# A change to a kernel

A Trainium2 kernel in raw Bass. Each change is traced through the code before it is run; then its result is given, and at the end why.

## The inputs

From the reference program:

~~~python
D_MODEL = 2048
BATCH = 1
SEQ = 256
DEPTH = 1
N_HEADS = 8
N_KV_HEADS = 2
HEAD_DIM = 128
ATTN_WIDTH = N_HEADS * HEAD_DIM
KV_WIDTH = N_KV_HEADS * HEAD_DIM
ROPE_THETA = 500000.0
ROPE_FRACTION = 4
IDX_HEADS = 16
IDX_DIM = 64
TOPK_MAX = 256
Q_BLOCK = 128
POOL_GROUPS = 4
POOL_WINDOWS = (2, 4, 8, 16)
POOL_WIDTH = D_MODEL - ATTN_WIDTH
POOL_GROUP_DIM = POOL_WIDTH // POOL_GROUPS
MIX_WIDTH = ATTN_WIDTH + POOL_WIDTH
N_EXPERT_GROUPS = 4
EXPERTS_PER_GROUP = 8
N_EXPERTS = N_EXPERT_GROUPS * EXPERTS_PER_GROUP
EXPERT_TOPK = 2
D_EXPERT = 512
NORM_EPS = 1e-6
PROJ_SPLITS = (ATTN_WIDTH, KV_WIDTH, KV_WIDTH, IDX_HEADS * IDX_DIM, IDX_DIM, IDX_HEADS, POOL_WIDTH)
PROJ_WIDTH = sum(PROJ_SPLITS)
DEPTH_2 = 2
BLOCK = 128
LRU_WIDTH = 1024
LRU_BLOCKS = 8
LRU_BLOCK_DIM = LRU_WIDTH // LRU_BLOCKS
CONV_WIDTH = 4
LRU_C = 8.0
SWA_Q_HEADS = 16
SWA_KV_HEADS = 2
SWA_HEAD_DIM = 64
SWA_GROUP = SWA_Q_HEADS // SWA_KV_HEADS
SWA_WIDTH = SWA_Q_HEADS * SWA_HEAD_DIM
WINDOW = 128
def setup_inputs(seed=0):
    out = dict(first_inputs(seed))
    for name, value in second_inputs(seed + 1).items():
        if name != "x":
            out[name + "_2"] = value
    return out
def setup_inputs(seed=0):
    import zlib
    import numpy as np
    out = dict(_drawn_inputs(seed))
    spreads = {}
    factors = {'norm1_g': 5.511,
     'q_norm_g': 8.0,
     'k_norm_g': 8.0,
     'pool_scale': 5.719,
     'norm2_g': 3.677,
     'l0_gate_x_b_2': 64.0,
     'l0_gate_a_b_2': 64.0,
     'l0_sinks_2': 7.796,
     'l1_q_norm_2': 8.0,
     'l1_kv_norm_2': 8.0,
     'l1_lambda_q1_2': 21.667,
     'l1_lambda_q2_2': 17.362,
     'l1_subln_2': 36.375,
     'l0_conv_b_2': 3.555}
    for name, (base, spread) in spreads.items():
        noise = np.random.default_rng([zlib.crc32(name.encode()), seed]).standard_normal(out[name].shape)
        drawn = base * np.exp(spread * noise) if base else spread * noise
        out[name] = __import__('jax').numpy.asarray(drawn.astype(out[name].dtype))
    for name, factor in factors.items():
        out[name] = (out[name] * factor).astype(out[name].dtype)
    return out
~~~

## The kernel

This version passes the check below. Parts that the changes do not touch are left out, as marked.

~~~python
from contextlib import ExitStack
import numpy as np
import concourse.bass as bass
from concourse import mybir
ALU = mybir.AluOpType
ACT = mybir.ActivationFunctionType
AX = mybir.AxisListType
F32 = mybir.dt.float32
F32R = mybir.dt.float32r
I32 = mybir.dt.int32
P = 128
D = 2048
S = 256
NT = S // P
KD = D // P
EPS = 1e-6
UNIT = 2048
HALF = UNIT // 2
LAND = (9, 7)
PARTS = 4
SLOTS = 12
NEG = -1.0e38
TAKEN = -3.0e38
N_EXPERTS, N_GROUPS, PER_GROUP, DE = 32, 4, 8, 512
CAP = 32
MAX_TILES = 2 * S // CAP + N_EXPERTS - 1
LAMBDA_INIT = 0.8 - 0.6 * float(np.exp(-0.3))
LRU_C = 8.0
POOL_WINDOWS = (2, 4, 8, 16)
COLS = {}
def _cols():
    at = 0
    for name, n in (("c", 16), ("b_ada", 96), ("norm1_g", 16), ("q_norm_g", 1), ("k_norm_g", 1),
                    ("pool_scale", 8), ("norm2_g", 16), ("gain0", 16), ("gain1", 16), ("gain_f", 16),
                    ("conv_w", 32), ("conv_b", 8), ("gx_b", 8), ("ga_b", 8), ("lam", 8),
                    ("q_norm", 6), ("kv_norm", 4), ("subln", 1), ("sinks", 16), ("dl", 256)):
        COLS[name] = (at, n)
        at += n
    return at
NCOLS = _cols()
CONST = {}
def _const_cols():
    at = 0
    for name, n in (("ident", 128), ("tri", 128), ("rot1", 128), ("rot2", 128), ("rot3", 128),
                    ("cos1", 256), ("sin1", 256), ("cos2", 256), ("sin2", 256), ("cos3", 256),
                    ("sin3", 256), ("causal", 512), ("band", 256), ("icount", 64), ("slot", 128),
                    ("group", 4), ("rev", 8), ("tile", 48), ("cap", 8)):
        CONST[name] = (at, n)
        at += n
    return at
NCONST = _const_cols()
def constants():
    t = np.zeros((P, NCONST), np.float32)
    def put(name, a):
        lo, n = CONST[name]
        t[:, lo:lo + n] = np.asarray(a, np.float32).reshape(P, n)
# ... lines 57 to 62 left out
        rot = np.zeros((P, P))
# ... lines 64 to 85 left out
    put("slot", np.broadcast_to(np.tile(np.arange(CAP), P // CAP)[None], (P, P)))
    put("group", (p[:, None] // CAP) == np.arange(P // CAP)[None])
    put("rev", np.broadcast_to(np.arange(8, 0, -1)[None], (P, 8)))
    put("tile", np.broadcast_to(np.arange(48)[None], (P, 48)))
    put("cap", np.broadcast_to(CAP * np.arange(8)[None], (P, 8)))
    return t
class Order:
    def __init__(self):
        self.steps = {"pe": [], "act": [], "dve": []}
        self.at = {"pe": {}, "act": {}, "dve": {}}
        self.units = []
        self.pieces = []
        self.pieces_of = {}
        self.freed_by = []
        self.halves = []
        self.halves_of = {}
        self.last_use = {}
        self.acc = []
        self.misc = []
        self.early = []
        self.lagged = []
        self.ahead = []
    def add(self, engine, *step):
        assert step not in self.at[engine], step
        self.steps[engine].append(step)
        self.at[engine][step] = len(self.steps[engine])
    def piece(self, key, h, floats, engine, *step):
        if h == 0:
            self.units.append(key)
        self.pieces_of.setdefault(key, []).append(len(self.pieces))
        self.pieces.append((self.units.index(key), h * floats, floats))
        self.freed_by.append((engine, step))
    def will_split_mix(self, name):
        self.ahead += [((name, n), h) for h in range(2) for n in range(2)]
        self.will_split([(name, n) for n in range(2, KD)])
    def will_split(self, keys):
        self.ahead += [(key, h) for key in keys for h in range(2)]
    def load(self, n=1):
        for key, h in self.ahead[:n]:
            q = len(self.halves)
            self.halves.append(len(self.pieces))
            self.halves_of.setdefault(key, []).append(q)
            self.piece(key, h, 6 * P if key[0] == "uq" else HALF, "dve", "lo", q)
            self.add("act", "hi", q)
            self.add("dve", "lo", q)
        del self.ahead[:n]
    def tick(self):
        now, self.lagged = self.lagged, []
        for n, what, x in now:
            if n > 1:
                self.lagged.append((n - 1, what, x))
            else:
                what(x)
    def drain(self):
        while self.lagged:
            self.tick()
    def mix_head(self, name, *groups):
        for n in range(2):
            self.add("pe", "part", (name, n), 0)
            self.last_use[self.halves_of[name, n][0]] = ("part", (name, n), 0)
            self.load()
            self.tick()
        self.drain()
        self.split_mix(name, *groups)
        self.misc.append(("ssum", name))
    def proj(self, x, halves=None, post=None, loads=1, between=None, first=0):
        if halves is None:
            keys = [(*x, 0), (*x, 1)] if x[0] in PAIRS else [x]
            halves = [q for key in keys for q in self.halves_of[key]]
        for i, q in enumerate(halves):
            if i < first:
                continue
            step = ("proj", x) if i == len(halves) - 1 else ("part", x, i)
            self.add("pe", *step)
            self.last_use[q] = step
            if i < len(halves) - 1:
                self.load()
                if between:
                    between()
        self.acc.append(("proj", x))
        self.add("act", "evac", x)
        if x[0] == "wi":
            self.add("pe", "wiT")
            self.misc.append(("wiT",))
            self.add("dve", "wi")
        if post == "res":
            self.add("dve", "res", x)
            self.add("act", "sq", x)
        self.load(loads)
        if between:
            between()
        self.tick()
        if post == "nr":
            self.lagged.append((1, self.norm_head, x))
            self.lagged.append((2, self.norm_tail, x))
            self.lagged.append((3, self.rotate, x))
        if post == "r":
            self.lagged.append((1, self.rotate, x))
        if post == "res":
            self.lagged.append((1, self.add_squares, x))
    def add_squares(self, x):
        if x[1]:
            self.add("dve", "sqsum", x)
        if x[1] == KD - 1:
            self.sum_squares(x)
    def sum_squares(self, x):
        self.add("pe", "ss", x)
    def norm_input(self, name):
        self.add("dve", "ssum", name)
        self.add("act", "sqrtn", name)
        self.add("dve", "rstd", name)
        self.add("dve", "scaled", name, 0)
        for g in range(4):
            if g < 3:
                self.add("dve", "scaled", name, g + 1)
            for c in range(4 * g, 4 * g + 4):
                self.add("act", "hh", name, c)
                self.add("dve", "hl", name, c)
    def split_mix(self, name, *groups):
        for c in groups:
            self.add("act", "mh", name, c)
            self.add("dve", "ml", name, c)
    def norm_head(self, x):
        self.add("pe", "nrm", x)
        self.misc.append(("nrm", x))
        self.add("dve", "nrm", x)
    def norm_tail(self, x):
        self.add("act", "sqrt", x)
        self.add("dve", "qn", x)
    def rotate(self, x):
        self.add("pe", "rot", x)
        (self.early if x[0] in ("k", "ki", "qi", "q") else self.misc).append(("rot", x))
        self.add("dve", "rot", x)
    def job(self, j):
        self.add("pe", "S", j)
        self.add("dve", "soft", j)
        self.lagged.append((1, self.exponents, j))
        self.lagged.append((2, self.scale, j))
        self.lagged.append((3, self.turn, j))
        self.lagged.append((4, self.values, j))
    def exponents(self, j):
        self.add("act", "exp", j)
    def scale(self, j):
        self.add("dve", "scale", j)
    def turn(self, j):
        self.add("pe", "T", j)
        self.add("act", "pt", j)
    def values(self, j):
        self.add("pe", "O", j)
        self.add("dve", "out", j)
ADA_RATE = 0.85
PAIRS = ("v", "bv", "dv")
def order_a():
    o = Order()
    o.add("dve", "setup")
    o.add("act", "silu_c")
    o.add("dve", "spread_c")
    def ada_t(b):
        o.add("pe", "adaT", b)
        o.add("dve", "adaT", b)
    def ada(b, q):
        if q == 1 and ("adaT", b - 1) not in o.at["pe"] and b:
            ada_t(b - 1)
        for h in range(2):
            o.piece(("ada", b, q), h, HALF, "pe", "ada", b, q)
        o.add("pe", "ada", b, q)
        if q == 3:
            o.add("act", "evac", ("ada", b))
    o.add("dve", "softplus0")
    o.add("act", "softplus1")
# ... lines 256 to 258 left out
    for b in range(8):
        for q in range(4):
            ada(b, q)
        if b == 2:
            o.add("act", "sqx")
# ... lines 264 to 273 left out
    o.will_split([("p", n) for n in range(8)])
    o.will_split_mix("wo")
    o.load(2)
    o.add("dve", "h1")
    for c in range(KD + 1):
        if c < KD:
            o.add("dve", "h", "x", c)
            o.add("act", "hh", "x", c)
        if c:
            o.add("dve", "hl", "x", c - 1)
    o.load(2)
    left = [(b, q) for b in range(8, 24) for q in range(4)]
    owed = [0.0]
    def between():
        owed[0] += ADA_RATE
        while owed[0] >= 1 and left:
            owed[0] -= 1
            b, q = left.pop(0)
            ada(b, q)
    idx = [(qt, c) for qt in range(2) for c in range(8)]
    for x, post in rest:
        o.proj(x, post=post, between=between)
        if x[0] == "q":
            for _ in range(2):
                i = idx.pop(0)
                o.add("pe", "idx", i)
                o.acc.append(("idx", i))
                o.add("act", "evac", ("idx", i))
                o.add("dve", "idx", i)
    while len(left) % 4:
        ada(*left.pop(0))
    done = 24 - len(left) // 4
    ada_t(done - 1)
    o.add("dve", "topk", 0)
    o.proj(("p", 0))
    o.proj(("p", 1))
    o.job(0)
    o.proj(("p", 2))
    o.add("dve", "pool", 0)
    o.proj(("p", 3))
    o.job(1)
    o.add("dve", "pool", 1)
    o.proj(("p", 4))
    o.add("dve", "topk", 1)
    o.proj(("p", 5))
    o.job(2)
    o.proj(("p", 6))
    o.add("dve", "pool", 2)
    o.tick()
    o.proj(("p", 7))
    o.job(3)
    o.add("dve", "pool", 3)
    o.tick()
    o.tick()
    for g in range(4):
        for dc in range(2):
            o.add("pe", "pmm", (g, dc))
            o.acc.append(("pmm", (g, dc)))
            o.add("act", "evac", ("pmm", (g, dc)))
    o.split_mix("wo", 2, 3, 0)
    o.mix_head("wo", 1)
    for n in range(KD):
        o.proj(("wo", n), post="res", between=between, first=int(n < 2))
    while left:
        ada(*left.pop(0))
    ada_t(23)
    o.add("dve", "cols")
    o.drain()
    o.add("dve", "ssum", "wo")
    o.add("act", "sqrtn", "wo")
    o.add("dve", "rstd", "wo")
    o.acc.append(("router",))
    for c in range(KD):
        o.add("dve", "h2", c)
        o.add("act", "h2", c)
# ... lines 349 to 395 left out
    def lru_gates(p):
        for n in (2 * p, 2 * p + 1):
            o.add("pe", "lgate", n)
            if n % 2:
                o.acc.append(("lgate", n))
            o.add("act", "evac", ("lgate", n))
            o.add("dve", "lruA", n)
    def lru_decay(p):
        o.add("act", "lruB", p)
        o.add("dve", "lruC", p)
    def lru_scan(p):
        o.add("act", "lruD", p)
        for n in (2 * p, 2 * p + 1):
            o.add("dve", "lruE", n)
# ... lines 410 to 458 left out
    def dkz(p):
        o.add("dve", "dkz", p)
    def dnorm_squares(p):
        o.add("act", "dsq", p)
    def dnorm_sums(p):
        o.add("pe", "dn", p)
        o.misc.append(("dn", p))
        o.add("dve", "dn", p)
    def dnorm_apply(p):
        o.add("act", "dsqrt", p)
        o.add("dve", "dfin", p)
# ... lines 470 to 484 left out
    def q_up(u):
        for h, c in enumerate((2 * u, 2 * u + 1)):
            o.proj(("qn", c) if c < 8 else ("qr", c - 8), halves=[o.halves_of["uq", u][h]],
                   post=None if c < 8 else "r")
    def kv_up(u):
        for c in (2 * u, 2 * u + 1):
            o.proj(("kn", c), halves=[o.halves_of["ukv", u][0]], loads=c % 2)
        o.proj(("vm", u), halves=[o.halves_of["ukv", u][1]])
# ... lines 493 to 523 left out
A = order_a()
BC = order_bc()
def program(nc, t):
    with ExitStack() as ctx:
        def sb(name, shape, dt=F32):
            return ctx.enter_context(nc.sbuf_tensor(name, shape, dt))
        def sem(name):
            return ctx.enter_context(nc.semaphore(name))
        X = sb("X", [P, KD, S])
# ... lines 533 to 535 left out
        SB = sb("SB", [P, 2, 4, S])
        PTS = sb("PTS", [P, NT, 4, P])
        ones = sb("ones", [P, P])
        ada = sb("ada", [P, 96])
# ... lines 540 to 546 left out
        def inside(name, shape, dt, kib):
            return nc.alloc_sbuf_tensor_at(name, shape, dt, offset=arena_at + 1024 * kib)
        WH = inside("WH", [P, PARTS, HALF], F32R, 0)
        WL = inside("WL", [P, PARTS, HALF], F32R, 4 * PARTS)
        HH = inside("HH", [P, KD, S], F32R, 8 * PARTS)
        HL = inside("HL", [P, KD, S], F32R, 8 * PARTS + KD)
# ... lines 553 to 556 left out
        def W(a, n=1):
            if a >= 68:
                return high_a[:, a - 68:a - 68 + n, :]
            if a >= 48:
                return high_bc[:, a - 48:a - 48 + n, :]
            assert a + n <= 48
            return low[:, a:a + n, :]
        def K(name, lo=0, n=None):
            at, size = CONST[name]
            return cst[:, at + lo:at + lo + (size - lo if n is None else n)]
        def C(name, lo=0, n=None):
            at, size = COLS[name]
            return col[:, at + lo:at + lo + (size - lo if n is None else n)]
        acc = [ctx.enter_context(nc.psum_tensor(f"acc{i}", [P, 512], F32)) for i in range(2)]
        psS = ctx.enter_context(nc.psum_tensor("psS", [P, 4, S], F32))
        psT = ctx.enter_context(nc.psum_tensor("psT", [P, NT, 4, P], F32))
        psO = ctx.enter_context(nc.psum_tensor("psO", [P, 4, P], F32))
        psM = ctx.enter_context(nc.psum_tensor("psM", [P, 512], F32))
        bankS = [psS[:, 0:2, :].rearrange("p a b -> p (a b)"), psS[:, 2:4, :].rearrange("p a b -> p (a b)")]
        bankT = [psT[:, n, :, :].rearrange("p a b -> p (a b)") for n in range(2)]
        bankO = psO[:, :, :].rearrange("p a b -> p (a b)")
# ... lines 578 to 581 left out
        done = [{e: sem(f"{e}_done{k}") for e in ("pe", "act", "dve")} for k in range(2)]
# ... lines 583 to 589 left out
        MIX = 0
# ... lines 591 to 600 left out
        PW = W(aPW, 8).rearrange("p a s -> p (a s)").rearrange("p (g k d) -> p g k d", g=4, k=2)
        GW = W(bGW, 8).rearrange("p a s -> p (a s)").rearrange("p (w n d) -> p w n d", w=2, n=8)
        WR = W(aWR, 3).rearrange("p a s -> p (a s)")[:, 0:KD * 36].rearrange("p (k n) -> p k n", n=36)
        AD = W(aAD, 2).rearrange("p a s -> p (a s)")
# ... lines 605 to 607 left out
        lamn, wi, top = small[:, 49:50], small[:, 64:96], small[:, 96:112]
# ... lines 609 to 615 left out
        SG = scr[:, 0:64].rearrange("p (t c) -> p t c", t=NT)
        SG2 = scr[:, 64:128].rearrange("p (t c) -> p t c", t=NT)
        J = scr[:, 128:256]
        SWA_ = scr[:, 256:512].rearrange("p (t c) -> p t c", t=NT)
        H1T = scr[:, 512:640].rearrange("p (c m) -> p c m", m=CAP)
        H3T = scr[:, 640:768].rearrange("p (c m) -> p c m", m=CAP)
        AT = scr[:, 768:896].rearrange("p (c m) -> p c m", m=CAP)
        SL1 = scr[:, 896:1024].rearrange("p (c m) -> p c m", m=CAP)
        ident = K("ident")
        def jobs_of(o):
            return [s[1] for s in o.steps["pe"] if s[0] == "S"]
        def keys_of(j):
            return P * ((j[-1] if isinstance(j, tuple) else j // 2) + 1)
        def qt_of(j):
            return j[-1] if isinstance(j, tuple) else j // 2
        def rot_of(x):
            return {"k": "rot1", "q": "rot1", "ki": "rot2", "qi": "rot2"}.get(x[0], "rot3")
        def rot_chunk(x):
            at = {"k": aK, "q": aQ, "ki": aKR, "qi": aQI, "kr": dKX, "qr": cQR}[x[0]]
            return W(at + x[1])[:, 0, :]
        def scaled_at(c):
            return 60 + c % 8
        def pooled(g):
            return W(aPR + 2 * g, 2)
        rt = W(68, 12).rearrange("p a s -> p (a s)")
        RTS = W(aKR).rearrange("p a s -> p (a s)")
        LG = rt[:, 0:72].rearrange("p (t n) -> p t n", t=NT)
# ... lines 643 to 647 left out
        MM = rt[:, 448:512].rearrange("p (t n) -> p t n", t=NT)
# ... lines 649 to 655 left out
        def M_of(tt):
            return MM[:, tt, :]
        block = ctx.enter_context(nc.Block())
        @block.sync
        def _(sp):
            sp.dma_start(col[:, :], t["cols"]).then_inc(table_in, 16)
            sp.dma_start(cst[:, 0:P], t["const"][:, 0:P]).then_inc(table_in, 16)
            def stream(k, o, src, tiles=None):
                for p, (u, lo, floats) in enumerate(o.pieces):
                    slot = p % LAND[k]
                    if p >= LAND[k]:
                        engine, step = o.freed_by[p - LAND[k]]
                        sp.wait_ge(done[k][engine], o.at[engine][step])
                    sp.dma_start(land[k][:, slot, 0:floats], src[u, :, lo:lo + floats]).then_inc(unit_in[k][slot], 16)
                    if k == 0 and p == LAND[0] - 1:
                        sp.dma_start(X[:, :, :], t["xT"]).then_inc(x_in, 16)
                    if o.units[u] == ("ada", 7, 3) and lo:
                        sp.dma_start(cst[:, P:NCONST], t["const"][:, P:NCONST]).then_inc(rest_in, 16)
                    if o.units[u] == ("bs", 0) and lo:
                        sp.wait_ge(moe["y_added"], tiles * 8 + 10)
                        sp.dma_start(GW.rearrange("p w n d -> p (w n d)"), t["w_gates"]).then_inc(aux_in, 16)
                    if o.units[u] == ("wo", 1) and lo:
                        sp.dma_start(WR.rearrange("p k n -> p (k n)"), t["w_route"]).then_inc(aux_in, 16)
                        sp.wait_ge(done[0]["pe"], A.at["pe"][("S", 3)])
                        sp.dma_start(PW.rearrange("p g k d -> p (g k d)"), t["w_pool"]).then_inc(aux_in, 16)
            stream(0, A, t["stream_a"])
            sp.wait_ge(done[0]["pe"], A.at["pe"][("proj", ("wo", KD - 1))])
            for s in range(SLOTS):
                sp.dma_start(ring[:, s, :], (t["w1"], t["w3"], t["w2"])[s // 4][0, s % 4, :, :]).then_inc(tile_in[s], 16)
            sp.wait_ge(done[0]["dve"], A.at["dve"][("place",)])
            sp.wait_ge(done[0]["act"], len(A.steps["act"]))
            sp.wait_ge(done[0]["pe"], len(A.steps["pe"]))
            tiles = sp.value_load(sti[0:1, 48:49], min_val=1, max_val=MAX_TILES)
            with sp.Fori(1, tiles) as i:
                e = sp.value_load(sti[0:1, bass.ds(i, 1)], min_val=0, max_val=N_EXPERTS - 1)
                for s in range(SLOTS):
                    sp.wait_ge(moe["w_used"], i * SLOTS + (s + 1 - SLOTS))
                    src = (t["w1"], t["w3"], t["w2"])[s // 4]
                    sp.dma_start(ring[:, s, :],
                                 src[bass.ds(e, 1), s % 4, :, :].rearrange("e p n -> (e p) n")).then_inc(tile_in[s], 16)
            sp.wait_ge(moe["w_used"], tiles * SLOTS)
            stream(1, BC, t["stream_bc"], tiles)
            for g in range(4):
                sp.wait_ge(done[1]["dve"], BC.at["dve"][("final", g)])
                sp.dma_start(t["out"][:, 4 * g:4 * g + 4, :], W(MIX + 4 * g, 4)).then_inc(out_done, 16)
            sp.wait_ge(out_done, 64)
        @block.tensor
        def _(pe):
            def needs(k, engine, o, *step):
                pe.wait_ge(done[k][engine], o.at[engine][step])
            def landed(k, o, p):
                pe.wait_ge(unit_in[k][p % LAND[k]], 16 * (p // LAND[k] + 1))
                return land[k][:, p % LAND[k], :]
            def attention(k, o, kind, j, jobs):
                n = jobs.index(j)
                qt, nk = qt_of(j), keys_of(j)
# ... lines 712 to 752 left out
                if kind == "O":
# ... lines 754 to 760 left out
                    else:
                        heads = 2 if j[0] == "d" else 4
                        for h in range(heads):
                            for kt in range(qt + 1):
                                mm = pe.matmul(psO[:, h, :], V_c[:, kt, heads * j[1] + h, :], PTS[:, kt, h, :],
                                               start=(kt == 0), stop=(kt == qt))
                mm.then_inc(done[k]["pe"], 1)
            def product(k, o, x, i, bank):
                name, n = x
                last = True
# ... lines 771 to 789 left out
                for tt in range(NT if wide else 1):
                    for z, (w, h, term, kk) in enumerate(terms):
                        if normed and term == 0:
                            needs(k, "dve", o, "hl", normed, rows[kk])
                        if x in (("qr", 0), ("kn", 0)) and term == 0:
                            needs(k, "dve", o, "cl", *(("cq", kk) if name == "qr" else ("ckv", kk)))
                        if x in (("wo", 0), ("wb", 0), ("wc", 0)) and term == 0 and kk % 4 == 0:
                            needs(k, "dve", o, "ml", name, rows[kk] // 4)
                        stop = last and z == len(terms) - 1
                        if wide:
                            mm = pe.matmul(bank[:, S * tt:S * tt + S], h[:, rows[kk], P * tt:P * tt + P], w[:, kk, :],
                                           start=(z == 0 and i == 0 and tt == 0), stop=stop, skip_group_check=True)
                        else:
                            mm = pe.matmul(bank[:, 0:S], w[:, kk, :], h[:, rows[kk], :], start=(z == 0 and i == 0), stop=stop)
                mm.then_inc(done[k]["pe"], 1)
            READ = {"wiT": "wi", "routeT": "top1", "ssx": "ssx", "nrm": "nrm", "rot": "rot", "cum": "place", "ssum": "ssum", "dn": "dn"}
            FIRST_SS = (("wo", KD - 1), ("moe", 0), ("wb", KD - 1), ("cq", 0), ("ckv", 0), ("wc", KD - 1))
            LAST = {"cq": 5, "ckv": 3}
            def run(k, o):
                jobs = jobs_of(o)
                nr = [s[1] for s in o.steps["pe"] if s[0] == "nrm"]
                def bank_of(step):
                    n = o.acc.index(step)
                    if n >= 2:
                        prev = o.acc[n - 2]
                        needs(k, "act", o, "evac", prev[1] if prev[0] == "proj" else prev)
                    return acc[n % 2]
                def misc_free(item):
                    n = o.misc.index(item)
                    if n:
                        prev = o.misc[n - 1]
                        needs(k, "dve", o, READ[prev[0]], *prev[1:])
                for step in o.steps["pe"]:
# ... lines 823 to 829 left out
                        product(k, o, x, i, bank_of(("proj", x)))
                        continue
                    if what == "ada":
                        if step[1:] == (0, 0):
                            needs(k, "dve", o, "spread_c")
                        _, b, q = step
                        bank = bankO
                        if q == 0 and b:
                            needs(k, "act", o, "evac", ("ada", b - 1))
                        if q == 0 and ("O", 3) in o.at["pe"] and o.at["pe"][("O", 3)] < o.at["pe"][step]:
                            needs(k, "dve", o, "out", 3)
                        w = [landed(k, o, p).rearrange("p (c n) -> p c n", c=2) for p in o.pieces_of["ada", b, q]]
                        for c in range(4):
                            mm = pe.matmul(bank[CAP * c:CAP * c + CAP, :], cB[:, 4 * q + c, :], w[c // 2][:, c % 2, :],
                                           start=(q == 0), stop=(q == 3), tile_position=(0, CAP * c))
                    elif what == "adaT":
                        needs(k, "act", o, "evac", ("ada", step[1]))
                        if step[1]:
                            needs(k, "dve", o, "adaT", step[1] - 1)
                        if o.at["pe"][("T", 3)] < o.at["pe"][step]:
                            needs(k, "act", o, "pt", 3)
                        for c in range(4):
                            mm = pe.transpose(bankT[1][:, P * c:P * c + P], AD[:, P * c:P * c + P], ident)
                    elif what == "wiT":
                        misc_free(step)
                        needs(k, "act", o, "evac", ("wi", 0))
                        for tt in range(NT):
                            mm = pe.transpose(psM[:, P * tt:P * tt + P], W(aWI)[:, 0, P * tt:P * tt + P], ident)
                    elif what == "ssx":
                        needs(k, "dve", o, "setup")
                        needs(k, "act", o, "sqx")
                        for c in range(KD):
                            mm = pe.matmul(psM[:, 0:S], ones[:, :], W(MIX + c)[:, 0, :], start=(c == 0), stop=(c == KD - 1))
                    elif what == "ss":
                        x = step[1]
# ... lines 865 to 954 left out
                    else:
                        raise AssertionError(step)
                    mm.then_inc(done[k]["pe"], 1)
            pe.wait_ge(table_in, 32)
            run(0, A)
# ... lines 960 to 964 left out
            GS = W(mGS, 2).rearrange("p a s -> p (a s)")
            XG = W(mXG, 2).rearrange("p a s -> p (a s)").rearrange("p (c n m) -> p c n m", c=4, m=CAP)
            HS = W(mHS, 4).rearrange("p (b a) s -> p b (a s)", b=2)
            OE = W(mOE, 2).rearrange("p a s -> p (a s)")
            SJ = W(mSJ, 4)
            SW = W(mSW).rearrange("p a s -> p (a s)").rearrange("p (t c) -> p t c", t=NT)
            H2 = W(mH2, 16).rearrange("p a s -> p (a s)").rearrange("p (t d) -> p t d", t=NT)
            def gather(i):
                pe.wait_ge(moe["pick_ready"], i + 1)
                for tt in range(NT):
                    for n in range(4):
                        mm = pe.matmul(bG[CAP * n:CAP * n + CAP, :], SG[:, tt, :], H2[:, tt, 512 * n:512 * n + 512],
                                       start=(tt == 0), stop=(tt == NT - 1), tile_position=(0, CAP * n))
                mm.then_inc(moe["g_full"], 1)
            def gather_t(i):
                pe.wait_ge(moe["g_copied"], i + 1)
                for c in range(4):
                    mm = pe.transpose(bGT[:, P * c:P * c + P], GS[:, P * c:P * c + P], ident)
                mm.then_inc(moe["gt_full"], 1)
            def spread(i):
                pe.wait_ge(moe["scw_ready"], i + 1)
                for tt in range(NT):
                    mm = pe.transpose(bG[:, P * tt:P * tt + P], SW[:, tt, :], ident)
                mm.then_inc(moe["sct_full"], 1)
            def scatter(i):
                pe.wait_ge(moe["oe_ready"], i + 1)
                pe.wait_ge(moe["scj_ready"], i + 1)
                for m in range(8):
                    c, half = m // 2, m % 2
                    pe.wait_ge(moe["y_added"], i * 8 + m + 1)
                    pe.matmul(ybank[m % 2], OE[:, P * c:P * c + P], SJ[:, 2 * half:2 * half + 2, :],
                              start=True, stop=True).then_inc(moe["y_full"], 1)
            gather(0)
            gather_t(0)
# ... lines 999 to 1031 left out
        def _(act):
            link = [0]
            def then(ins):
                link[0] += 1
                ins.then_inc(act_link, 1)
                act.wait_ge(act_link, link[0])
            def run(k, o):
                jobs = jobs_of(o)
                count = 0
                nr = [s[1] for s in o.steps["pe"] if s[0] == "nrm"]
                idx = [s[1] for s in o.steps["pe"] if s[0] == "idx"]
                def needs(engine, *step):
                    act.wait_ge(done[k][engine], o.at[engine][step])
                def evac(x):
                    item = ("proj", x) if ("proj", x) in o.at["pe"] else (*x, 3) if x[0] == "ada" else x
                    bank = None if x[0] == "ada" else psM if item not in o.acc else acc[o.acc.index(item) % 2]
                    needs("pe", *item)
                    name, n = x if len(x) > 1 else (x[0], 0)
                    if name == "ada":
                        if n:
                            needs("pe", "adaT", n - 1)
                        return act.activation(AD, bankO, ACT.Copy)
                    a = bank[:, 0:S]
                    if name in ("k", "q"):
                        i = nr.index(x)
                        if i >= 2:
                            needs("pe", "nrm", nr[i - 2])
                        act.activation(rot_chunk(x), a, ACT.Copy)
                        return act.activation(W(aSQ + i % 2)[:, 0, :], a, ACT.Square)
# ... lines 1061 to 1130 left out
                for step in o.steps["act"]:
                    what = step[0]
                    if count:
                        act.wait_ge(done[k]["act"], count)
                    if what == "evac":
                        ins = evac(step[1])
# ... lines 1137 to 1255 left out
                    else:
                        raise AssertionError(step)
                    ins.then_inc(done[k]["act"], 1)
                    count += 1
            act.wait_ge(table_in, 32)
            run(0, A)
            act.wait_ge(done[0]["act"], len(A.steps["act"]))
            act.wait_ge(done[0]["dve"], A.at["dve"][("place",)])
            tiles = act.value_load(sti[0:1, 48:49], min_val=1, max_val=MAX_TILES)
            GS = W(mGS, 2).rearrange("p a s -> p (a s)")
            XG = W(mXG, 2).rearrange("p a s -> p (a s)")
            HS = W(mHS, 4).rearrange("p (b a) s -> p b (a s)", b=2)
            OE = W(mOE, 2).rearrange("p a s -> p (a s)")
            ST = W(mST).rearrange("p a s -> p (a s)")
            def copy_gather(i, first=False):
                act.wait_ge(moe["g_full"], i + 1)
                if not first:
                    act.wait_ge(moe["gt_full"], i)
                act.activation(GS, acc[0][:, :], ACT.Copy).then_inc(moe["g_copied"], 1)
            def copy_inputs(i):
                act.wait_ge(moe["gt_full"], i + 1)
                act.activation(XG, acc[1][:, :], ACT.Copy).then_inc(moe["xg_ready"], 1)
            copy_gather(0, True)
            copy_inputs(0)
            with act.Fori(0, tiles) as i:
# ... lines 1281 to 1289 left out
                act.wait_ge(moe["y_full"], i * 8 + 8)
                act.activation(OE, bankO, ACT.Copy).then_inc(moe["oe_ready"], 1)
                copy_inputs(i + 1)
                act.wait_ge(moe["sct_full"], i + 1)
# ... lines 1294 to 1298 left out
        def _(dve):
            link = [0]
            def then(ins):
                link[0] += 1
                ins.then_inc(dve_link, 1)
                dve.wait_ge(dve_link, link[0])
            def shifted_add(out, a, d):
                dve.tensor_copy(out[:, :, 0:d], a[:, :, 0:d])
                then(dve.tensor_tensor(out[:, :, d:S], a[:, :, d:S], a[:, :, 0:S - d], ALU.add))
            def first_max(x, m, key, one, n, lead):
                then(dve.tensor_tensor(key, x, m[:, :, None].to_broadcast([P, NT, n]), ALU.is_equal))
                then(dve.tensor_tensor(key, key, lead[:, None, :].to_broadcast([P, NT, n]), ALU.mult))
                then(dve.tensor_reduce(r1[:, 7, :], key, AX.X, ALU.max))
                then(dve.tensor_tensor(one, key, r1[:, 7, :][:, :, None].to_broadcast([P, NT, n]), ALU.is_equal))
            def run(k, o):
# ... lines 1314 to 1316 left out
                RT = W(aRT if k == 0 else dRT)[:, 0, :]
                T2 = W(aT2 if k == 0 else dT2)[:, 0, :]
                def needs(engine, *step):
                    dve.wait_ge(done[k][engine], o.at[engine][step])
                def softmax_head(j):
                    n, nk, qt = jobs.index(j), keys_of(j), qt_of(j)
# ... lines 1323 to 1382 left out
                def rms(n, width):
                    return dve.tensor_scalar(RT, psM[:, 0:S], 1.0 / width, EPS, ALU.mult, ALU.add)
                for step in o.steps["dve"]:
                    what = step[0]
                    if count:
                        dve.wait_ge(done[k]["dve"], count)
                    if what == "setup":
                        dve.memset(ones[:, :], 1.0)
# ... lines 1391 to 1433 left out
                        src, at = (cCQ, 0) if name == "cq" else (cCKV, 6)
                        ins = dve.tensor_tensor(HL[:, at + c, :], W(src + c)[:, 0, :], HH[:, at + c, :].bitcast(F32), ALU.subtract)
                    elif what == "adaT":
                        b = step[1]
                        needs("pe", "adaT", b)
                        a = ada[:, 4 * b:4 * b + 4]
                        then(dve.tensor_reduce(a, bankT[1].rearrange("p (c r m) -> p c r m", c=4, m=CAP)[:, :, :, 0],
                                               AX.X, ALU.add))
                        ins = dve.tensor_tensor(a, a, C("b_ada", 4 * b, 4), ALU.add)
                    elif what == "h1":
                        ins = dve.scalar_tensor_tensor(out=g1, in0=sc1, scalar=1.0, in1=C("norm1_g"), op0=ALU.add, op1=ALU.mult)
                    elif what == "cols":
                        ins = dve.scalar_tensor_tensor(out=g2, in0=sc2, scalar=1.0, in1=C("norm2_g"), op0=ALU.add, op1=ALU.mult)
                    elif what == "wi":
                        needs("pe", "wiT")
                        ins = dve.tensor_scalar(wis.rearrange("p (t h) -> p t h", t=NT),
                                                psM[:, 0:S].rearrange("p (t n) -> p t n", t=NT)[:, :, 0:16],
                                                (64 ** -0.5) * (16 ** -0.5), None, ALU.mult)
                    elif what == "nrm":
# ... lines 1453 to 1711 left out
                    else:
                        raise AssertionError(step)
                    ins.then_inc(done[k]["dve"], 1)
                    count += 1
            dve.wait_ge(table_in, 32)
            run(0, A)
            dve.wait_ge(done[0]["dve"], len(A.steps["dve"]))
            dve.wait_ge(done[0]["pe"], len(A.steps["pe"]))
            tiles = dve.value_load(sti[0:1, 48:49], min_val=1, max_val=MAX_TILES)
            OE = W(mOE, 2).rearrange("p a s -> p (a s)")
            ST = W(mST).rearrange("p a s -> p (a s)")
            SJ = W(mSJ, 4)
            SW = W(mSW).rearrange("p a s -> p (a s)").rearrange("p (t c) -> p t c", t=NT)
            YT = W(mYT, 16)
# ... lines 1726 to 1734 left out
            dve.tensor_copy(J, K("slot")).then_inc(moe["j_ready"], 1)
            def pick(i, first=False):
                dve.wait_ge(moe["j_ready"], i + 1)
                if not first:
                    dve.wait_ge(moe["g_full"], i)
                for tt in range(NT):
                    dve.tensor_scalar(SG2[:, tt, :], J[:, 0:CAP], slot(0, tt), None, ALU.is_equal)
                    ins = dve.tensor_scalar(SG[:, tt, :], J[:, 0:CAP], slot(1, tt), None, ALU.is_equal)
                ins.then_inc(moe["pick_half"], 1)
                dve.wait_ge(moe["pick_half"], i + 1)
                dve.tensor_tensor(SG, SG, SG2, ALU.add).then_inc(moe["pick_ready"], 1)
            def weigh(i, first=False):
                if not first:
                    dve.wait_ge(moe["sct_full"], i)
                for tt in range(NT):
                    dve.tensor_scalar(SWA_[:, tt, :], J, slot(0, tt), weight(0, tt), ALU.is_equal, ALU.mult)
                    ins = dve.tensor_scalar(SW[:, tt, :], J, slot(1, tt), weight(1, tt), ALU.is_equal, ALU.mult)
                ins.then_inc(moe["weigh_half"], 1)
                dve.wait_ge(moe["weigh_half"], i + 1)
                dve.tensor_tensor(SW, SW, SWA_, ALU.add).then_inc(moe["scw_ready"], 1)
                dve.wait_ge(moe["scw_ready"], i + 1)
                dve.tensor_scalar(J, J, float(CAP), None, ALU.add).then_inc(moe["j_ready"], 1)
            def add_out(m, i):
                c, half = m // 2, m % 2
                y = YT[:, 8 * half + c:8 * half + c + 5:4, :]
                src = [psM, acc[1]][m % 2][:, :].rearrange("p (a s) -> p a s", a=2)
                dve.wait_ge(moe["y_full"], i * 8 + m + 1)
                dve.tensor_tensor(y, src, y, ALU.add).then_inc(moe["y_added"], 1)
# ... lines 1763 to 1790 left out
def _unit(w):
    k, n = w.shape
    return w.reshape(k // P, P, n).transpose(1, 0, 2).reshape(P, -1)
def _stream(order, part):
    out = np.zeros((len(order.units), P, UNIT), np.float32)
    for u, key in enumerate(order.units):
        a = part(key)
        out[u, :, 0:a.shape[1]] = a
    return out
def kernel(**inputs):
# ... lines 1801 to 1811 left out
    def twice(w):
        return np.concatenate([w, w], axis=1)
    def part_a(key):
# ... lines 1815 to 1822 left out
        if name == "wi":
            return _unit(np.tile(w_in[:, off["wi"]:off["wi"] + 16], (1, 8)))
# ... lines 1825 to 1851 left out
    def column(v):
        return v.reshape(-1, P).T
    def rows(v):
        return np.broadcast_to(v.reshape(1, -1), (P, v.size))
# ... lines 1856 to 1881 left out
    t = {k: nc.dram_tensor(f"in_{k}", v.shape, F32, kind="ExternalInput").ap() for k, v in arrays.items()}
    t["out"] = nc.dram_tensor("out_0", (P, KD, S), F32, kind="ExternalOutput").ap()
# ... lines 1884 to 1887 left out
~~~

## The check

Each version is built for the chip and then run in the instruction-level simulator with its race detector on. The run must end, and the outputs must be finite and agree with the reference within bounds. A version can fail by a data race, a semaphore race, a deadlock, NaN or inf, wrong values, a read of memory that it has not written, or a refusal by the build. The simulator fills memory that was never written with NaN and refuses most reads of bytes that still belong to an earlier tile. The race detector takes semaphore waits and drains, with what follows from them, as order. Queue order serves between TensorE's matmuls and transposes, except in the row-tile case below; on another engine it does not order a compute instruction's write after an earlier compute instruction's read, whatever the distance. It also counts as data races, when nothing orders them, two engines on one PSUM bank and 32-partition quadrant, reads included; two matmuls from different row tiles of one tiling mode into one bank and quadrant; and two Pool instructions in which different Q7 cores both read or both write the same 16 partitions, the cores being counted from each operand's start partition. A wait on an engine's compute instruction covers its earlier compute instructions. Most reads of SBUF or PSUM bytes last written under another tensor's name are refused, padding included.

## Change 1, to the kernel above

~~~diff
--- before.py
+++ after.py
@@ -89,6 +89,7 @@
     put("tile", np.broadcast_to(np.arange(48)[None], (P, 48)))
     put("cap", np.broadcast_to(CAP * np.arange(8)[None], (P, 8)))
     return t
+LAGS = {"a": (1, 2, 3, 4), "b": (1, 2, 3, 4), "d": (1, 2, 3, 4), "m": (1, 3, 5, 6)}
 class Order:
     def __init__(self):
         self.steps = {"pe": [], "act": [], "dve": []}
@@ -102,6 +103,7 @@
         self.last_use = {}
         self.acc = []
         self.misc = []
+        self.small_bank = set()
         self.early = []
         self.lagged = []
         self.ahead = []
@@ -219,10 +221,9 @@
     def job(self, j):
         self.add("pe", "S", j)
         self.add("dve", "soft", j)
-        self.lagged.append((1, self.exponents, j))
-        self.lagged.append((2, self.scale, j))
-        self.lagged.append((3, self.turn, j))
-        self.lagged.append((4, self.values, j))
+        kind = j[0] if isinstance(j, tuple) else "a"
+        for lag, stage in zip(LAGS[kind], (self.exponents, self.scale, self.turn, self.values)):
+            self.lagged.append((lag, stage, j))
     def exponents(self, j):
         self.add("act", "exp", j)
     def scale(self, j):
@@ -233,19 +234,23 @@
     def values(self, j):
         self.add("pe", "O", j)
         self.add("dve", "out", j)
-ADA_RATE = 0.85
+ADA_RATE = (0.85, 0.7, 0.7)
 PAIRS = ("v", "bv", "dv")
 def order_a():
     o = Order()
     o.add("dve", "setup")
     o.add("act", "silu_c")
     o.add("dve", "spread_c")
+    shared = [False]
     def ada_t(b):
         o.add("pe", "adaT", b)
         o.add("dve", "adaT", b)
     def ada(b, q):
         if q == 1 and ("adaT", b - 1) not in o.at["pe"] and b:
             ada_t(b - 1)
+        if q == 0 and shared[0]:
+            o.small_bank.add(b)
+            o.misc.append(("adaT", b))
         for h in range(2):
             o.piece(("ada", b, q), h, HALF, "pe", "ada", b, q)
         o.add("pe", "ada", b, q)
@@ -284,8 +289,8 @@
     o.load(2)
     left = [(b, q) for b in range(8, 24) for q in range(4)]
     owed = [0.0]
-    def between():
-        owed[0] += ADA_RATE
+    def between(rate=ADA_RATE[0]):
+        owed[0] += rate
         while owed[0] >= 1 and left:
             owed[0] -= 1
             b, q = left.pop(0)
@@ -300,30 +305,38 @@
                 o.acc.append(("idx", i))
                 o.add("act", "evac", ("idx", i))
                 o.add("dve", "idx", i)
-    while len(left) % 4:
-        ada(*left.pop(0))
-    done = 24 - len(left) // 4
-    ada_t(done - 1)
+    def close():
+        while len(left) % 4:
+            ada(*left.pop(0))
+        ada_t(23 - len(left) // 4)
+    close()
     o.add("dve", "topk", 0)
     o.proj(("p", 0))
     o.proj(("p", 1))
     o.job(0)
-    o.proj(("p", 2))
+    shared[0], owed[0] = True, 0.0
+    def among():
+        between(ADA_RATE[1])
+    def after():
+        between(ADA_RATE[2])
+    o.proj(("p", 2), between=among)
     o.add("dve", "pool", 0)
-    o.proj(("p", 3))
+    o.proj(("p", 3), between=among)
     o.job(1)
     o.add("dve", "pool", 1)
-    o.proj(("p", 4))
+    o.proj(("p", 4), between=among)
     o.add("dve", "topk", 1)
-    o.proj(("p", 5))
+    o.proj(("p", 5), between=among)
     o.job(2)
-    o.proj(("p", 6))
+    o.proj(("p", 6), between=among)
     o.add("dve", "pool", 2)
     o.tick()
-    o.proj(("p", 7))
+    o.proj(("p", 7), between=among)
     o.job(3)
     o.add("dve", "pool", 3)
     o.tick()
+    close()
+    shared[0], owed[0] = False, 0.0
     o.tick()
     for g in range(4):
         for dc in range(2):
@@ -333,7 +346,7 @@
     o.split_mix("wo", 2, 3, 0)
     o.mix_head("wo", 1)
     for n in range(KD):
-        o.proj(("wo", n), post="res", between=between, first=int(n < 2))
+        o.proj(("wo", n), post="res", between=after, first=int(n < 2))
     while left:
         ada(*left.pop(0))
     ada_t(23)
@@ -674,12 +687,12 @@
                     if o.units[u] == ("bs", 0) and lo:
                         sp.wait_ge(moe["y_added"], tiles * 8 + 10)
                         sp.dma_start(GW.rearrange("p w n d -> p (w n d)"), t["w_gates"]).then_inc(aux_in, 16)
-                    if o.units[u] == ("wo", 1) and lo:
+                    if o.units[u] == ("wo", 2) and not lo:
                         sp.dma_start(WR.rearrange("p k n -> p (k n)"), t["w_route"]).then_inc(aux_in, 16)
                         sp.wait_ge(done[0]["pe"], A.at["pe"][("S", 3)])
                         sp.dma_start(PW.rearrange("p g k d -> p (g k d)"), t["w_pool"]).then_inc(aux_in, 16)
             stream(0, A, t["stream_a"])
-            sp.wait_ge(done[0]["pe"], A.at["pe"][("proj", ("wo", KD - 1))])
+            sp.wait_ge(done[0]["pe"], max(A.at["pe"][("proj", ("wo", KD - 1))], A.at["pe"][("adaT", 23)]))
             for s in range(SLOTS):
                 sp.dma_start(ring[:, s, :], (t["w1"], t["w3"], t["w2"])[s // 4][0, s % 4, :, :]).then_inc(tile_in[s], 16)
             sp.wait_ge(done[0]["dve"], A.at["dve"][("place",)])
@@ -802,7 +815,7 @@
                         else:
                             mm = pe.matmul(bank[:, 0:S], w[:, kk, :], h[:, rows[kk], :], start=(z == 0 and i == 0), stop=stop)
                 mm.then_inc(done[k]["pe"], 1)
-            READ = {"wiT": "wi", "routeT": "top1", "ssx": "ssx", "nrm": "nrm", "rot": "rot", "cum": "place", "ssum": "ssum", "dn": "dn"}
+            READ = {"adaT": "adaT", "wiT": "wi", "routeT": "top1", "ssx": "ssx", "nrm": "nrm", "rot": "rot", "cum": "place", "ssum": "ssum", "dn": "dn"}
             FIRST_SS = (("wo", KD - 1), ("moe", 0), ("wb", KD - 1), ("cq", 0), ("ckv", 0), ("wc", KD - 1))
             LAST = {"cq": 5, "ckv": 3}
             def run(k, o):
@@ -833,7 +846,9 @@
                         if step[1:] == (0, 0):
                             needs(k, "dve", o, "spread_c")
                         _, b, q = step
-                        bank = bankO
+                        bank = psM[:, :] if b in o.small_bank else bankO
+                        if q == 0 and b in o.small_bank:
+                            misc_free(("adaT", b))
                         if q == 0 and b:
                             needs(k, "act", o, "evac", ("ada", b - 1))
                         if q == 0 and ("O", 3) in o.at["pe"] and o.at["pe"][("O", 3)] < o.at["pe"][step]:
@@ -848,8 +863,9 @@
                             needs(k, "dve", o, "adaT", step[1] - 1)
                         if o.at["pe"][("T", 3)] < o.at["pe"][step]:
                             needs(k, "act", o, "pt", 3)
+                        bank = psM[:, :] if step[1] in o.small_bank else bankT[1]
                         for c in range(4):
-                            mm = pe.transpose(bankT[1][:, P * c:P * c + P], AD[:, P * c:P * c + P], ident)
+                            mm = pe.transpose(bank[:, P * c:P * c + P], AD[:, P * c:P * c + P], ident)
                     elif what == "wiT":
                         misc_free(step)
                         needs(k, "act", o, "evac", ("wi", 0))
@@ -1050,7 +1066,7 @@
                     if name == "ada":
                         if n:
                             needs("pe", "adaT", n - 1)
-                        return act.activation(AD, bankO, ACT.Copy)
+                        return act.activation(AD, psM[:, :] if n in o.small_bank else bankO, ACT.Copy)
                     a = bank[:, 0:S]
                     if name in ("k", "q"):
                         i = nr.index(x)
@@ -1437,7 +1453,7 @@
                         b = step[1]
                         needs("pe", "adaT", b)
                         a = ada[:, 4 * b:4 * b + 4]
-                        then(dve.tensor_reduce(a, bankT[1].rearrange("p (c r m) -> p c r m", c=4, m=CAP)[:, :, :, 0],
+                        then(dve.tensor_reduce(a, (psM[:, :] if b in o.small_bank else bankT[1]).rearrange("p (c r m) -> p c r m", c=4, m=CAP)[:, :, :, 0],
                                                AX.X, ALU.add))
                         ins = dve.tensor_tensor(a, a, C("b_ada", 4 * b, 4), ALU.add)
                     elif what == "h1":
~~~

### Trace

1. Hunks in order.
 - `LAGS` and `job`: lag per job kind. Kind "a" keeps (1, 2, 3, 4); only "m" moves to (1, 3, 5, 6).
 - `small_bank`: an empty set on the order object.
 - `ADA_RATE` becomes a tuple. `ada(b, q)` gains an entry into `small_bank` and `misc` when `q == 0 and shared[0]`.
 - `between` takes a rate, and `close()` holds the old padding and `ada_t`.
 - The projections `("p", 2)` to `("p", 7)` get `between=among` at 0.7; a second `close()` ends the window.
 - The `wo` loop uses `after` at 0.7.
 - sync: the aux loads move from piece ("wo", 1) high to ("wo", 2) low; the ring wait becomes a `max` with `("adaT", 23)`.
 - `READ` gains "adaT".
 - PE "ada": `psM` in place of `bankO` for blocks in `small_bank`, plus `misc_free`. PE "adaT": `psM` in place of `bankT[1]`.
 - ACT evac and the DVE "adaT" read choose their banks by the same test.

2. `LAGS`: jobs of order A are integers, so `kind` is "a" and the lags are unchanged there. Tuple jobs index by `j[0]`. The key set holds a, b, d and m; the lines that create the tuple jobs are left out, although "d" appears in `j[0] == "d"`. Order A, which runs first, is unaffected.

3. How many ada units fall in the window? `proj` for `("p", n)` has two halves: `will_split` adds `(key, h)` for h in 0, 1. `between` is called once after half 0 (`if i < len(halves) - 1`) and once after `self.load(loads)`, so twice per projection. Six projections give 12 calls at 0.7, with `owed` reset to 0.0, for a sum of 8.4.
 The trips are: call 1, 0.7, none; call 2, 1.4, one unit, 0.4 kept; call 3, 1.1, a second unit; and so on to the eighth unit by call 12. That is 8 units, hence two whole blocks of four, if `left` still holds them.

4. Does `left` hold eight units then? It starts with 16 blocks, or 64 units. The definition of `rest` is left out. From the split widths, the projections other than p are at most q 8, k 2, qi 8, ki 1, wi 1 and a v pair. At two calls each, and four for the pair, that is 44 calls, or 37 units at 0.85, which `close()` pads to 40. About 24 units remain, blocks 18 to 23. The exact first block is not needed; call it B, so 18 on this count. `close()` emits `ada_t(23 - 24 // 4)` = adaT 17, the block before B.

5. The PE order that `ada` makes in the window. The changed function is:
 `if q == 1 and ("adaT", b - 1) not in o.at["pe"] and b: ada_t(b - 1)`
 `if q == 0 and shared[0]: o.small_bank.add(b); o.misc.append(("adaT", b))` (joined here on one line).
 First block: (18, 0) appends misc ("adaT", 18). At (18, 1), adaT 17 is already present from `close()`, so nothing is added. (18, 2) and (18, 3) follow, the latter with the ACT evac of ("ada", 18).
 Second block: (19, 0) appends misc ("adaT", 19) and adds PE step ("ada", 19, 0). Only at (19, 1) is `ada_t(18)` called, which adds PE ("adaT", 18) and DVE ("adaT", 18).
 The PE sequence is therefore ... ada 18 q0..q3, ada 19 q0, adaT 18, ada 19 q1 ... , with attention and projection steps interleaved.

6. What does ada 19 q0 wait for? The emitter has `if q == 0 and b in o.small_bank: misc_free(("adaT", b))`. `small_bank` is complete by emission time, so 19 is in it. `misc_free` takes `n = o.misc.index(("adaT", 19))` and `prev = o.misc[n - 1]`, then `needs(k, "dve", o, READ[prev[0]], *prev[1:])`.
 Could something sit in `misc` between the two entries? Candidates are nrm, rot and ssum. A lagged nrm from the last projection of `rest` has lag 1 and fires in the tick of `("p", 0)`, before the window. `rotate` of k, ki, q or qi goes to `early`, not `misc`. Job stages add nothing to `misc`. ssum comes in `mix_head`, after the second `close()`. So `prev` is ("adaT", 18) and the wait is on the DVE count of step ("adaT", 18).

7. Can that count be reached without PE passing ada 19 q0? The DVE step reads `needs("pe", "adaT", b)` with b = 18 first. That PE step is emitted after ada 19 q0 in `o.steps["pe"]`, and `for step in o.steps["pe"]` issues in that order on one queue. The wait is a `pe.wait_ge` ahead of ada 19 q0's matmuls, so PE stops there. adaT 18 is never issued, DVE stops at its adaT 18, and the counter never arrives.
 Is adaT 18 added anywhere earlier? For a block of the window, `ada_t` is called only from `ada` at q == 1 of the next block, from `close()` and at the end. The second `close()` comes after the window and would give adaT 19. Nothing breaks the cycle.

8. Why did the older code not have this? With `bankO` for accumulation and `bankT[1]` for the transpose, ada b q0 waited only for `"evac", ("ada", b - 1)`, an ACT step fed by ada b-1 q3, which is earlier on PE. The new single bank makes q0 of the next block depend on a transpose scheduled behind it. A first block alone would be safe: for 18 q0 the previous misc item is an earlier nrm or wiT, with its reader already satisfiable.

9. Does another failure come first? Block 18 writes `psM` after `misc_free` on the prior misc item's DVE reader, and the ACT evac waits for `("ada", 18, 3)`. The transpose into `psM` of block 18 is the one not reached. All ada matmuls of a block use the full 128-row contraction with column tiles `(0, CAP * c)`, the same form as before. No new operand is illegal: ACT and DVE read `psM` in fp32, which PSUM allows.

10. Remaining hunks, briefly. The aux loads wait for `("S", 3)`, which PE would reach after the window but for the stall. The ring wait on adaT 23 orders the reuse of the weights' area. `ada_t(23)` is added once: blocks 20 to 23 need 16 units, and 30 calls at 0.7 give 21. No duplicate trips the assertion in `add`.

11. Weighing. One fault is certain on every schedule: PE waits at the second shared block's q0 for a DVE read whose PE transpose lies later in PE's own queue. It is met in order A, before any output. The uncertain part is only the left-out `rest`, which would have to leave fewer than two blocks to avoid it, and the widths count against that. The forecast is a deadlock.

Verdict before the run: it deadlocks (chance of passing: 3 in 100).

### Result

The version deadlocked.

~~~text
DeadlockException: Deadlock detected!
simulate(): machine quiescent with 7 timeline(s) still parked — deadlock:
  Core 0: PE waits for DVE, DVE waits for PE.
  The program has branches, so an instruction said to be still to come may never run.
  Core 0: PE is stuck at I-3479 (EventSemaphore, just before kernel.py:858): dve_done0 (Sem122) is 181 and must be >= 186. DVE I-16194 (TensorCopy, kernel.py:1388) would add 1, but DVE is stuck at it; 105 more instructions would add to it.
  Core 0: DVE is stuck at I-16194 (TensorCopy, kernel.py:1388): pe_done0 (Sem120) is 200 and must be >= 202. PE I-3484 (Matmult, kernel.py:858) would add 1, but comes 5 instructions after I-3479, where PE is stuck; 90 more instructions would add to it.
  Core 0: PL is stuck at I-18756 (EventSemaphore): barrier_Pool_Activation_PE_DVE_SP_gather (Sem96) is 0 and must be >= 4. SP I-18753 (Drain, just after kernel.py:713) would add 1, but comes 382 instructions after I-499, where SP is stuck; 3 more instructions would add to it.
  Core 0: ACT is stuck at I-12705 (Activation, kernel.py:1165): pe_done0 (Sem120) is 200 and must be >= 204. PE I-3484 (Matmult, kernel.py:858) would add 1, but comes 5 instructions after I-3479, where PE is stuck; 90 more instructions would add to it.
  Core 0: SP is stuck at I-499 (DMACopy, kernel.py:682): pe_done0 (Sem120) is 200 and must be >= 201. PE I-3484 (Matmult, kernel.py:858) would add 1, but comes 5 instructions after I-3479, where PE is stuck; 90 more instructions would add to it.
~~~

## Trying a fix

Steps 5 and 6 hold the fault. PE at I-3479, before the ada matmuls (858), needs `dve_done0` 186, the count of the first shared block's adaT; DVE waits at 181 for PE 202, behind that `ada`. With one shared bank, a repair must transpose each shared block before the next block's q0.

~~~diff
--- before.py
+++ after.py
@@ -247,5 +247,5 @@
         o.add("dve", "adaT", b)
     def ada(b, q):
-        if q == 1 and ("adaT", b - 1) not in o.at["pe"] and b:
+        if q == int(not shared[0]) and ("adaT", b - 1) not in o.at["pe"] and b:
             ada_t(b - 1)
         if q == 0 and shared[0]:
~~~

Inside the window the transpose of block b - 1 and its DVE read now precede `ada(b, 0)`, so `misc_free` waits for a step fed by earlier PE work. The transpose itself waits only for an earlier evac. Outside, q == 1 still decides, and no step is added twice. The aux loads come after S 3. The remaining risk is the "m" lags (1, 3, 5, 6), whose buffers rest on left-out lines. Chance of passing: 82 in 100.

The patched version passed the check.

The run confirms the cure; the patched version was not run on a chip. The next block's q0 now waits for the previous block's transpose and its DVE read, which one bank requires anyway. "waits only for an earlier evac" is false: the transpose of a block also waits for DVE's adaT of the block before it. "The aux loads come after S 3" is false for `WR`, issued before that wait. The "m" lags passed, but were not tested alone.

## Why change 1 failed

The rule is from the code: a step may not wait for a count that a later step of the same engine's queue must enable. Before the change, `bankO` and `bankT[1]` were separate, so a q0 after the first block's waited, besides its weights, for steps fed by earlier PE work. A chip would hang too: the Trainium skill's page on debugging hangs lists an unsatisfiable set of semaphore waits as a cause.

The trace in hindsight. The forecast was right, and for the right cause; steps 5 and 6 decided it.

Step 7 is false in "DVE stops at its adaT 18": DVE stopped four steps earlier, on a TensorCopy waiting for a PE step behind the parked `ada`. The cycle holds all the same.

Step 10 is false in "which PE would reach after the window": `o.job(3)` stands before the second `close()`, so S 3 is queued inside it. Its "The aux loads wait for `("S", 3)`" is false for `WR`, whose load is issued before that wait; only the load of `PW` follows it.

Step 8 is false in "waited only for": the older code also has `needs(k, "dve", o, "out", 3)` before a q0 that follows O 3. That wait is on an earlier PE step's reader, so the step's conclusion holds.

Block numbers 18 and 19 rest on the left-out `rest`, as do step 8's "earlier nrm or wiT" and step 4's count of calls. The DVE wait in front of the `ada` matmuls, with the cure, shows that a second block began in the window, but not its number.

To carry over. When an accumulation and its later transpose are moved onto one shared PSUM bank, check that the transpose whose read releases the bank is queued on PE before the next use that waits for that read.
